# A change to a kernel

A Trainium2 kernel in Tile. Each change is traced through the code before it is run; then its result is given, and at the end why.

## The inputs

From the reference program:

~~~python
D_MODEL = 1024
BATCH = 1
SEQ = 256
DEPTH = 2
HEAD_DIM = 64
A_HEADS = 8
A_WIDTH = A_HEADS * HEAD_DIM
B_WIDTH = 512
C_GROUPS = 4
C_WIDTH = 512
D_HEADS = 8
D_WIDTH = D_HEADS * HEAD_DIM
MOBA_BLOCK = 256
MOBA_TOPK = 3
MOBA_Q_CHUNK = 128
CONV_K = 31
SGU_CHUNK = 128
SB_Q_BLOCK = 128
D_FF = 2816
ROPE_THETA = 10000.0
RMS_EPS = 1e-6
LN_EPS = 1e-5
N_EVEN = (DEPTH + 1) // 2
N_ODD = DEPTH // 2
AB_IN = 3 * A_WIDTH + 2 * B_WIDTH
CD_IN = 2 * C_WIDTH + 3 * D_WIDTH
kernel_name = "hybrid_moba_conv_gmlp_stickbreak_trunk"
_first_inputs = setup_inputs
_narrow_inputs = setup_inputs
_drawn_inputs = setup_inputs
def setup_inputs(seed: int = 0) -> dict:
    key = jax.random.key(seed)
    ks = jax.random.split(key, 17)
    f32 = jnp.float32
    nrm = lambda k, shape, s: jax.random.normal(k, shape, f32) * s
    return {
        'x': jax.random.normal(ks[0], (BATCH, SEQ, D_MODEL), f32),
        'norm_g': 1.0 + nrm(ks[1], (DEPTH, 6, D_MODEL), 0.02),
        'ffn_w_gate': nrm(ks[2], (DEPTH, 2, D_MODEL, D_FF), D_MODEL ** -0.5),
        'ffn_w_up': nrm(ks[3], (DEPTH, 2, D_MODEL, D_FF), D_MODEL ** -0.5),
        'ffn_w_down': nrm(ks[4], (DEPTH, 2, D_FF, D_MODEL), D_FF ** -0.5),
        'ab_w_in': nrm(ks[5], (N_EVEN, D_MODEL, AB_IN), D_MODEL ** -0.5),
        'ab_w_out': nrm(ks[6], (N_EVEN, A_WIDTH + B_WIDTH, D_MODEL), (A_WIDTH + B_WIDTH) ** -0.5),
        'conv_w': nrm(ks[7], (N_EVEN, CONV_K, B_WIDTH), CONV_K ** -0.5),
        'conv_b': nrm(ks[8], (N_EVEN, B_WIDTH), 0.02),
        'conv_ln_g': 1.0 + nrm(ks[9], (N_EVEN, B_WIDTH), 0.02),
        'conv_ln_b': nrm(ks[10], (N_EVEN, B_WIDTH), 0.02),
        'cd_w_in': nrm(ks[11], (N_ODD, D_MODEL, CD_IN), D_MODEL ** -0.5),
        'cd_w_out': nrm(ks[12], (N_ODD, C_WIDTH + D_WIDTH, D_MODEL), (C_WIDTH + D_WIDTH) ** -0.5),
        'sgu_ln_g': 1.0 + nrm(ks[13], (N_ODD, C_WIDTH), 0.02),
        'sgu_ln_b': nrm(ks[14], (N_ODD, C_WIDTH), 0.02),
        'sgu_w': nrm(ks[15], (N_ODD, C_GROUPS, SGU_CHUNK, SGU_CHUNK), SGU_CHUNK ** -0.5),
        'sgu_b': 1.0 + nrm(ks[16], (N_ODD, C_GROUPS, SGU_CHUNK), 0.02),
    }
def setup_inputs(seed=0):
    import zlib
    import numpy as np
    out = dict(_first_inputs(seed))
    spreads = {}
    factors = {}
    for name, (base, spread) in spreads.items():
        noise = np.random.default_rng([zlib.crc32(name.encode()), seed]).standard_normal(out[name].shape)
        drawn = base * np.exp(spread * noise) if base else spread * noise
        out[name] = __import__('jax').numpy.asarray(drawn.astype(out[name].dtype))
    for name, factor in factors.items():
        out[name] = (out[name] * factor).astype(out[name].dtype)
    return out
def setup_inputs(seed=0):
    out = dict(_narrow_inputs(seed))
    wider = {'conv_ln_g': 3.53, 'conv_ln_b': 3.83, 'sgu_ln_g': 12.0, 'sgu_ln_b': 12.0, 'sgu_b': 9.97}
    for name, times in wider.items():
        mean = out[name].mean()
        out[name] = (mean + times * (out[name] - mean)).astype(out[name].dtype)
    return out
def setup_inputs(seed=0):
    import zlib
    import numpy as np
    out = dict(_drawn_inputs(seed))
    spreads = {}
    factors = {}
    for name, (base, spread) in spreads.items():
        noise = np.random.default_rng([zlib.crc32(name.encode()), seed]).standard_normal(out[name].shape)
        drawn = base * np.exp(spread * noise) if base else spread * noise
        out[name] = __import__('jax').numpy.asarray(drawn.astype(out[name].dtype))
    for name, factor in factors.items():
        out[name] = (out[name] * factor).astype(out[name].dtype)
    return out
~~~

## The kernel

This version passes the check below.

~~~python
import math
from contextlib import ExitStack
import numpy as np
import concourse.bass as bass
import concourse.tile as tile
from concourse import mybir
from concourse._compat import with_exitstack
F32 = mybir.dt.float32
F32R = mybir.dt.float32r
BF16 = mybir.dt.bfloat16
AF = mybir.ActivationFunctionType
ALU = mybir.AluOpType
AX = mybir.AxisListType
P = 128
D = 1024
KD = D // P
FF = 2816
FC = 256
NFC = FF // FC
NH = 8
HD = 64
CW = 512
TAPS = 31
PAD = TAPS - 1
NEG = -1e30
PRE_SCALE = 1.0 / 32.0
NW = 9
NRAW = 5
LAG = 2.4
PAIRS = ((2, 3), (5, 6), (8, 9))
SIDE, EARLY = 13, 5
C_ID, C_ONES, C_MEAN, C_CAUSW, C_ROPE, C_MNEG, C_MSTRICT = 0, 128, 256, 384, 512, 768, 1024
C_KEEP, C_END = 768, 1280
def f32v(ap):
    return ap.bitcast(F32)
@with_exitstack
def trunk(ctx, tc, x, norm_g, w_gate, w_up, w_down, ab_in, ab_out, conv_w, conv_b, conv_g, conv_bb,
          cd_in, cd_out, sgu_g, sgu_b, sgu_w, sgu_bs, consts, out):
    nc = tc.nc
    cp = ctx.enter_context(tc.tile_pool(name="cp", bufs=1))
    wp = ctx.enter_context(tc.tile_pool(name="wp", bufs=1))
    sp = ctx.enter_context(tc.tile_pool(name="sp", bufs=1))
    pp = ctx.enter_context(tc.tile_pool(name="pp", bufs=1, space=bass.MemoryType.PSUM))
    def ps_acc(name, t):
        return pp.tile([P, 512], F32, tag=f"acc{t}", name=name, bufs=2)
    def ps_mm(name):
        return pp.tile([P, 512], F32, tag="mm", name=name, bufs=2)
    def ps_tr(name):
        return pp.tile([P, 512], F32, tag="tr", name=name, bufs=2)
    xs = [cp.tile([P, D], F32, name=f"x{t}") for t in range(2)]
    cst = cp.tile([P, C_KEEP], F32, name="cst")
    ident = cst[:, C_ID:C_ID + P]
    ones = cst[:, C_ONES:C_ONES + P]
    meanw = cst[:, C_MEAN:C_MEAN + P]
    causw = cst[:, C_CAUSW:C_CAUSW + P]
    mhalf = cp.tile([P, 1], F32, name="mhalf")
    nc.gpsimd.memset(mhalf, -0.5)
    early = cp.tile([P, 1], F32, name="early")
    nc.scalar.activation(early, mhalf, AF.Silu)
    def prep(loads, name):
        return split_raw(load(loads, name), name)
    def load(loads, name):
        raw = wp.tile([P, 2048], F32, tag="raw", name=f"raw_{name}", bufs=NRAW)
        for dst, src in loads(raw):
            nc.sync.dma_start(dst, src)
        return raw
    def split_raw(raw, name):
        units = []
        for u in range(2):
            hi = wp.tile([P, 1024], F32R, tag="hi", name=f"hi{u}_{name}", bufs=NW)
            lo = wp.tile([P, 1024], F32R, tag="lo", name=f"lo{u}_{name}", bufs=NW)
            r = raw[:, u * 1024:(u + 1) * 1024]
            nc.scalar.activation(hi, r, AF.Copy)
            nc.vector.tensor_tensor(lo, r, f32v(hi), op=ALU.subtract)
            units.append((hi, lo))
        return units
    def halves(t):
        return [(xs[t][:, o:o + 512], x[0, t * P:(t + 1) * P, o:o + 512]) for o in (0, 512)]
    def prep_gu(l, j, c):
        units = []
        for half in range(2):
            def loads(raw):
                v = raw.rearrange("p (k g f) -> p k g f", k=4, g=2)
                rows = slice(half * 512, half * 512 + 512)
                cols = slice(c * FC, (c + 1) * FC)
                if (l, j, c) == (0, 0, 0):
                    pairs = [(v[:, k:k + 2, g, :], w[l, j, half * 512 + k * P:half * 512 + (k + 2) * P, cols].rearrange("(k p) f -> p k f", p=P))
                             for k in (0, 2) for g, w in ((0, w_gate), (1, w_up))]
                    return pairs[:2] + halves(1) + pairs[2:] if half == 0 else pairs
                return [(v[:, :, g, :], w[l, j, rows, cols].rearrange("(k p) f -> p k f", p=P))
                        for g, w in ((0, w_gate), (1, w_up))]
            units += prep(loads, f"gu{l}{j}_{c}_{half}")
        return [(hi[:, o:o + 512], lo[:, o:o + 512]) for hi, lo in units for o in (0, 512)]
    def load_block(l, j, c, half):
        def loads(raw):
            v = raw.rearrange("p (k g f) -> p k g f", k=4, g=2)
            return [(v[:, :, g, :], w[l, j, half * 512:half * 512 + 512, c * FC:(c + 1) * FC].rearrange("(k p) f -> p k f", p=P))
                    for g, w in ((0, w_gate), (1, w_up))]
        return load(loads, f"b{l}{j}_{c}_{half}")
    def prep_in(w, c, name):
        units = []
        for half in range(2):
            def loads(raw):
                v = raw.rearrange("p (k f) -> p k f", k=4)
                return [(v, w[0, half * 512:half * 512 + 512, c * 512:(c + 1) * 512].rearrange("(k p) f -> p k f", p=P))]
            units += prep(loads, f"{name}_{c}_{half}")
        return [(hi[:, o:o + 512], lo[:, o:o + 512]) for hi, lo in units for o in (0, 512)]
    def prep_rows(w, r0, name):
        def loads(raw):
            v = raw.rearrange("p (k f) -> p k f", k=2)
            return [(v, w[r0:r0 + 256, :].rearrange("(k p) f -> p k f", p=P))]
        return prep(loads, name)
    def mm3(ps, xh, xl, wh, wl, first, last):
        nc.tensor.matmul(ps, xh, wh, start=first, stop=False)
        nc.tensor.matmul(ps, xh, wl, start=False, stop=False)
        nc.tensor.matmul(ps, xl, wh, start=False, stop=last)
    def transposes(src, name, n=4):
        ps = ps_tr(name)
        for i in range(n):
            nc.tensor.transpose(ps[:, i * P:(i + 1) * P], src[:, i * P:(i + 1) * P], ident)
        return ps
    def split(ps, hi, lo):
        nc.scalar.activation(hi, ps, AF.Copy)
        nc.vector.tensor_tensor(lo, ps, f32v(hi), op=ALU.subtract)
    def xT_tiles(t, name):
        hi = sp.tile([P, KD, P], F32R, tag=f"xh{t}", name=f"xh{t}_{name}")
        lo = sp.tile([P, KD, P], F32R, tag=f"xl{t}", name=f"xl{t}_{name}")
        return hi, lo
    def in_turn(dst, src):
        tc.keep_in_program_order(nc.sync.dma_start(dst, src))
    def row_of(row, n):
        return bass.AP(tensor=row.tensor, offset=row.offset, ap=[[0, P], [1, n]])
    def g_row(l, i):
        g = sp.tile([P, D], F32, tag="g", name=f"g{l}_{i}", bufs=1)
        in_turn(g, row_of(norm_g[l, i], D))
        return g
    def rstd_of(s, eps, name):
        v = sp.tile([P, 2], F32, tag="rv", name=f"v_{name}", bufs=4)
        nc.vector.tensor_scalar(v[:, 0:1], s[:, 0:1], s[:, 1:2], eps, op0=ALU.add, op1=ALU.add)
        nc.gpsimd.tensor_tensor(v[:, 1:2], v[:, 0:1], mhalf, op=ALU.pow)
        return v[:, 1:2]
    def ffn_norm(t, gi, name, r=None):
        hi, lo = xT_tiles(t, name)
        if r is None:
            s = sp.tile([P, 2], F32, tag="rs", name=f"s2_{name}{t}", bufs=4)
            for j in range(2):
                junk = sp.tile([P, 512], F32, tag="y", name=f"j2{j}_{name}{t}", bufs=2)
                nc.scalar.activation(junk, xs[t][:, j * 512:(j + 1) * 512], AF.Square, scale=PRE_SCALE, accum_out=s[:, j:j + 1])
            r = rstd_of(s, 1e-6, f"p{name}{t}")
        whole = []
        for j in range(2):
            y = sp.tile([P, 512], F32, tag="y", name=f"y{j}_{name}{t}", bufs=2)
            nc.scalar.activation(y, xs[t][:, j * 512:(j + 1) * 512], AF.Copy, scale=r)
            ps = transposes(y, f"xT{j}_{name}{t}")
            a = sp.tile([P, 512], F32, tag="tok", name=f"a{j}_{name}{t}", bufs=4)
            gk = gT[:, gi * KD + 4 * j:gi * KD + 4 * j + 4, None].to_broadcast([P, 4, P])
            nc.vector.tensor_tensor(a.rearrange("p (a b) -> p a b", b=P), ps.rearrange("p (a b) -> p a b", b=P), gk, op=ALU.mult)
            split(a, hi[:, 4 * j:4 * j + 4].rearrange("p a b -> p (a b)"), lo[:, 4 * j:4 * j + 4].rearrange("p a b -> p (a b)"))
            whole.append(a)
        return hi, lo, None, whole
    def pre_norm(t, gi, name):
        s = sp.tile([P, 2], F32, tag="rs", name=f"s2_{name}{t}", bufs=4)
        hi, lo = xT_tiles(t, name) if gi else [sp.tile([P, KD, P], F32R, tag=tag, name=f"{tag}_{name}{t}", bufs=1) for tag in (("S1", "S2"), ("S3", "tg"))[t]]
        for j in range(2):
            ps = transposes(xs[t][:, j * 512:(j + 1) * 512], f"xT{j}_{name}{t}")
            y = sp.tile([P, 512], F32, tag="y", name=f"y{j}_{name}{t}", bufs=2)
            gk = gT[:, gi * KD + 4 * j:gi * KD + 4 * j + 4, None].to_broadcast([P, 4, P])
            nc.vector.tensor_tensor(y.rearrange("p (a b) -> p a b", b=P), ps.rearrange("p (a b) -> p a b", b=P), gk, op=ALU.mult)
            split(y, hi[:, 4 * j:4 * j + 4].rearrange("p a b -> p (a b)"), lo[:, 4 * j:4 * j + 4].rearrange("p a b -> p (a b)"))
        for j in range(2):
            c = slice(j * 512, (j + 1) * 512)
            junk = sp.tile([P, 512], F32, tag="y", name=f"j2{j}_{name}{t}", bufs=2)
            nc.scalar.activation(junk, xs[t][:, c], AF.Square, scale=PRE_SCALE, accum_out=s[:, j:j + 1])
        return hi, lo, rstd_of(s, 1e-6, f"p{name}{t}"), None
    def post_norm(t, acc, g, half, name, last=False):
        sc = PRE_SCALE * (2.0 if half else 1.0)
        eps = 1e-6 * (4.0 if half else 1.0)
        s = sp.tile([P, 2], F32, tag="rs", name=f"s1_{name}{t}", bufs=4)
        tg = sp.tile([P, D], F32, tag="tg", name=f"tg_{name}{t}", bufs=1)
        for j in range(2):
            junk = sp.tile([P, 512], F32, tag="y", name=f"j1{j}_{name}{t}", bufs=2)
            nc.scalar.activation(junk, acc[j], AF.Square, scale=sc, accum_out=s[:, j:j + 1])
        r = rstd_of(s, eps, f"q{name}{t}")
        for j in range(2):
            nc.vector.tensor_tensor(tg[:, j * 512:(j + 1) * 512], acc[j], g[:, j * 512:(j + 1) * 512], op=ALU.mult)
        n = 4 if last else 2
        for j in range(n):
            c = slice(j * D // n, (j + 1) * D // n)
            nc.vector.scalar_tensor_tensor(xs[t][:, c], tg[:, c], r, xs[t][:, c], op0=ALU.mult, op1=ALU.add)
            if last:
                nc.sync.dma_start(out[0, t * P:(t + 1) * P, c], xs[t][:, c])
    def rows_product(t, acc, hi, lo, kts, units, first, last):
        for j in range(2):
            for i, kt in enumerate(kts):
                wh, wl = units[i]
                mm3(acc[j], hi[:, kt, :], lo[:, kt, :], wh[:, j * 512:(j + 1) * 512], wl[:, j * 512:(j + 1) * 512],
                    first and i == 0, last and i == len(kts) - 1)
    def ffn(l, j, pre, tail, hooks=()):
        gu_u, dn_u, hT, acc = {}, {}, {}, {}
        def both(_, c):
            gu_u[c] = prep_gu(l, j, c)
            if 1 not in pre:
                pre[1] = pre_norm(1, 0, "l0f0")
            ps = [ps_mm(f"gu{l}{j}_{t}_{c}") for t in range(2)]
            for u in range(0, KD, 2):
                for t in range(2):
                    for k in (u, u + 1):
                        mm3(ps[t], pre[t][0][:, k, :], pre[t][1][:, k, :], *gu_u[c][k], k == 0, k == KD - 1)
            for t in range(2):
                gated(t, c, ps[t])
            if (l, j, c) == (0, 0, 0):
                for t in range(2):
                    pre[t] = ffn_norm(t, 0, "l0n", pre[t][2])
        def GU(t, c):
            if c not in gu_u:
                gu_u[c] = prep_gu(l, j, c)
            hi, lo = pre[t][0:2]
            ps = ps_mm(f"gu{l}{j}_{t}_{c}")
            for k in range(KD):
                wh, wl = gu_u[c][k]
                mm3(ps, hi[:, k, :], lo[:, k, :], wh, wl, k == 0, k == KD - 1)
            gated(t, c, ps)
        def gated(t, c, ps):
            r = pre[t][2]
            sg = sp.tile([P, FC], F32, tag="p", name=f"sg{l}{j}_{t}_{c}", bufs=2)
            nc.scalar.activation(sg, ps[:, 0:FC], AF.Silu, scale=1.0 if r is None else r)
            h = sp.tile([P, FC], F32, tag="pts", name=f"h{l}{j}_{t}_{c}", bufs=2)
            if r is None:
                nc.vector.tensor_tensor(h, ps[:, FC:2 * FC], sg, op=ALU.mult)
            else:
                nc.vector.scalar_tensor_tensor(h, ps[:, FC:2 * FC], r, sg, op0=ALU.mult, op1=ALU.mult)
            hT[t, c] = h
        def T(t, c):
            h = hT[t, c]
            ps = transposes(h, f"hT{l}{j}_{t}_{c}", 2)
            d = sp.tile([P, 4, P], F32R, tag=("qT", "kT")[t], name=f"hs{l}{j}_{t}_{c}", bufs=2)
            hi, lo = d[:, 0:2, :], d[:, 2:4, :]
            split(ps[:, 0:FC], hi.rearrange("p a b -> p (a b)"), lo.rearrange("p a b -> p (a b)"))
            hT[t, c] = (hi, lo)
        def Dn(t, c):
            if c not in dn_u:
                dn_u[c] = prep_rows(w_down[l, j], c * FC, f"dn{l}{j}_{c}")
            if c == 0:
                acc[t] = [ps_acc(f"f{l}{j}_{t}_{i}", t) for i in range(2)]
            hi, lo = hT[t, c]
            rows_product(t, acc[t], hi, lo, (0, 1), dn_u[c], c == 0, c == NFC - 1)
            if c == NFC - 1:
                tail(t, acc[t])
        first = (l, j) == (0, 0)
        pairs = PAIRS
        S = {}
        def sums():
            (a11, a12), (a21, a22) = pre[0][3], pre[1][3]
            for n, dst, x, y, op in ((1, a22, a21, a22, ALU.add), (3, a21, a11, a21, ALU.subtract),
                                     (2, a11, a22, a11, ALU.subtract), (4, a12, a12, a11, ALU.subtract)):
                nc.vector.tensor_tensor(dst, x, y, op=op)
                d = sp.tile([P, 8, P], F32R, tag=f"S{n}" if n < 4 else "tg", name=f"S{n}_{l}{j}", bufs=1)
                split(dst, d[:, 0:4].rearrange("p a b -> p (a b)"), d[:, 4:8].rearrange("p a b -> p (a b)"))
                S[n] = (d[:, 0:4], d[:, 4:8])
        def block(t, half):
            return [pre[t][i][:, 4 * half:4 * half + 4] for i in range(2)]
        W = {}
        def product(ps, A, units, first, last):
            for k in range(4):
                wh, wl = units[k // 2]
                o = slice(k % 2 * 512, k % 2 * 512 + 512)
                tc_skip = dict(skip_group_check=True)
                nc.tensor.matmul(ps, A[0][:, k, :], wh[:, o], start=first and k == 0, stop=False, **tc_skip)
                nc.tensor.matmul(ps, A[0][:, k, :], wl[:, o], start=False, stop=False, **tc_skip)
                nc.tensor.matmul(ps, A[1][:, k, :], wh[:, o], start=False, stop=k == 3, **tc_skip)
        def M(i, a):
            b = a + 1
            n = f"{l}{j}_{a}"
            if i == 0:
                if not S:
                    sums()
                w = W[a] = {}
                w["m"] = sp.tile([P, 2, 512], F32, tag="cacc", name=f"m{n}")
                w["u"] = sp.tile([P, 2, 512], F32, tag="hpad", name=f"u{n}")
                w["b11"] = load_block(l, j, a, 0)
                units = split_raw(w["b11"], f"b11_{n}")
                w["b22"] = load_block(l, j, b, 1)
                w["b12"] = load_block(l, j, b, 0)
                w["X"] = ps_mm(f"gX{n}")
                product(w["X"], block(0, 0), units, True, False)
                nc.scalar.activation(w["m"][:, 0], w["X"], AF.Copy)
                return
            w = W[a]
            m1, m5, u1, u2 = w["m"][:, 0], w["m"][:, 1], w["u"][:, 0], w["u"][:, 1]
            if i == 1:
                nc.vector.tensor_tensor(w["b12"], w["b22"], w["b12"], op=ALU.subtract)
                nc.vector.tensor_tensor(w["b11"], w["b12"], w["b11"], op=ALU.add)
                units = split_raw(w["b11"], f"t2_{n}")
                w["b21"] = load_block(l, j, a, 1)
                w["Y"] = ps_mm(f"gY{n}")
                product(w["Y"], S[2], units, True, False)
                nc.vector.tensor_tensor(u1, w["Y"], m1, op=ALU.add)
            elif i == 2:
                units = split_raw(w["b21"], f"b21_{n}")
                product(w["X"], block(0, 1), units, False, True)
                gated(0, a, w["X"])
            elif i == 3:
                units = split_raw(w["b12"], f"t3_{n}")
                product(w["Y"], S[3], units, False, False)
                nc.vector.tensor_tensor(u2, w["Y"], m1, op=ALU.add)
            elif i == 4:
                nc.vector.tensor_tensor(w["b12"], w["b22"], w["b11"], op=ALU.subtract)
                units = split_raw(w["b12"], f"t1_{n}")
                w["X2"] = ps_mm(f"gX2{n}")
                product(w["X2"], S[1], units, True, False)
                nc.scalar.activation(m5, w["X2"], AF.Copy)
                nc.vector.tensor_tensor(u2, u2, m5, op=ALU.add)
                gated(1, b, u2)
            elif i == 5:
                nc.vector.tensor_tensor(w["b21"], w["b21"], w["b11"], op=ALU.subtract)
                units = split_raw(w["b21"], f"t4_{n}")
                product(w["Y"], block(1, 1), units, False, True)
                c = sp.tile([P, 512], F32, tag="va", name=f"c21_{n}", bufs=2)
                nc.vector.tensor_tensor(c, w["Y"], m1, op=ALU.add)
                gated(1, a, c)
            else:
                units = split_raw(w["b22"], f"b22_{n}")
                product(w["X2"], S[4], units, False, True)
                c = sp.tile([P, 512], F32, tag="va", name=f"c12_{n}", bufs=2)
                nc.vector.tensor_tensor(c, w["X2"], u1, op=ALU.add)
                gated(0, b, c)
        inside = {c for pair in pairs for c in pair}
        e = NFC - 1
        G = [(both, 0, 0), (both, 0, 1)] if first else [(GU, 0, 0), (GU, 0, 1), (T, 0, 0), (Dn, 0, 0), (GU, 1, 0), (GU, 1, 1)]
        for c in range(2, e):
            if c not in inside:
                G.append((both, 0, c))
            elif (c, c + 1) in pairs:
                G.extend((M, i, c) for i in range(7))
        G.append((GU, 0, e))
        makes = {2: (0, 0), 4: (1, 1), 5: (1, 0), 6: (0, 1)}
        price = {M: 1.0, GU: 2.0, both: 4.0, T: 0.1, Dn: 1.0}
        total = sum(price[f] for f, _, _ in G if f not in (T, Dn)) + 2
        seq, made, turned_, clock, gone, downs = [], [], [], 0.0, 0.0, 0
        def emit(f, t, c, cost):
            nonlocal clock
            seq.append((f, t, c))
            clock += cost
        hold = False
        def settle():
            nonlocal downs
            while True:
                if made and clock - made[0][0] >= 0.9:
                    _, t, c = made.pop(0)
                    emit(T, t, c, 0.1)
                    turned_.append((clock, t, c))
                elif [x for x in turned_ if not (hold and x[1])] and clock - turned_[0][0] >= 0.4 and downs < gone * 2 * NFC / total - LAG:
                    x = [x for x in turned_ if not (hold and x[1])][0]
                    turned_.remove(x)
                    _, t, c = x
                    emit(Dn, t, c, 1.0)
                    downs += 1
                else:
                    return
        for f, t, c in G:
            if f in (T, Dn):
                emit(f, t, c, price[f])
                made[:] = [m for m in made if m[1:] != (t, c)]
                downs += f is Dn
                continue
            emit(f, t, c, price[f])
            gone += price[f]
            hold = hold or (f, t, c) == (M, 6, pairs[-1][0])
            if f is both:
                made += [(clock, 0, c), (clock, 1, c)]
            elif f is GU:
                made.append((clock, t, c))
            elif t in makes:
                made.append((clock, makes[t][0], c + makes[t][1]))
            if (f, t, c) not in ((GU, 0, e), (GU, 0, 0)) and (first or (f, t, c) != (GU, 0, 1)):
                settle()
        late = [(T, t, c) for _, t, c in made if (t, c) != (0, e)]
        rest = [(t, c) for _, t, c in turned_] + [(t, c) for _, t, c in made if (t, c) != (0, e)]
        zero, one = [(Dn, t, c) for t, c in rest if t == 0], [(Dn, t, c) for t, c in rest if t == 1]
        seq += late + zero + [(T, 0, e)] + one[:-2] + [(Dn, 0, e), (GU, 1, e)] + one[-2:-1] + [(T, 1, e)] + one[-1:] + [(Dn, 1, e)]
        hooks = dict(hooks)
        for i, (f, t, c) in enumerate(seq):
            if i in hooks:
                hooks[i]()
            f(t, c)
    def in_proj(t, c, units, pre, name):
        hi, lo = pre[t][0:2]
        ps = ps_mm(f"{name}_{t}_{c}")
        for k in range(KD):
            mm3(ps, hi[:, k, :], lo[:, k, :], units[k][0], units[k][1], k == 0, k == KD - 1)
        return ps
    def tok(name, bufs=4):
        return sp.tile([P, 512], F32, tag="tok", name=name, bufs=bufs)
    turns = [(0, 0), (0, 1), (1, 0), (1, 1)] + [(t, ci) for ci in (2, 3, 4) for t in range(2)]
    def even_mixer(pre, tail):
        nm = "ab"
        units, oT = {}, {}
        order = [4, 3, 0, 1, 2]
        sg, qT, kT, va = {}, {}, {}, {}
        hpad = sp.tile([P, 4, PAD + 256], F32, tag="hpad", name="hpad")
        nc.gpsimd.memset(hpad[:, :, 256:256 + PAD], 0.0)
        cacc = sp.tile([P, 4, 256], F32, tag="cacc", name="cacc")
        cs = {}
        def rope_tables(t):
            cs[t] = sp.tile([P, P], F32, tag="cs", name=f"cs{t}", bufs=2)
            nc.vector.tensor_scalar(cs[t], cst[:, C_ROPE + t * P:C_ROPE + (t + 1) * P], pre[t][2], None, op0=ALU.mult)
        def rope(t, ps, name):
            v = ps.rearrange("p (h d) -> p h d", d=HD)
            t1 = tok(f"t1_{name}{t}")
            t2 = tok(f"t2_{name}{t}")
            t1v = t1.rearrange("p (h d) -> p h d", d=HD)
            t2v = t2.rearrange("p (h d) -> p h d", d=HD)
            c = cs[t][:, None, 0:HD].to_broadcast([P, NH, HD])
            s0 = cs[t][:, None, HD:HD + 32].to_broadcast([P, NH, 32])
            s1 = cs[t][:, None, HD + 32:2 * HD].to_broadcast([P, NH, 32])
            nc.vector.tensor_tensor(t1v, v, c, op=ALU.mult)
            nc.vector.tensor_tensor(t2v[:, :, 0:32], v[:, :, 32:64], s0, op=ALU.mult)
            nc.vector.tensor_tensor(t2v[:, :, 32:64], v[:, :, 0:32], s1, op=ALU.mult)
            nc.vector.tensor_tensor(t1, t1, t2, op=ALU.add)
            pt = transposes(t1, f"rT_{name}{t}")
            d = sp.tile([P, 4, P], F32, tag=name, name=f"{name}{t}", bufs=2)
            nc.scalar.activation(d.rearrange("p a b -> p (a b)"), pt, AF.Copy, scale=0.125 if name == "qT" else 1.0)
            return d
        def attention(t):
            oh, ol = xT_tiles(t, "oT")
            oT[t] = (oh, ol)
            nk = t + 1
            hb = 4 // nk
            w = nk * P
            po = ps_acc(f"po{t}", 0)
            nc.tensor.matmul(po, idb, zb, start=True, stop=False, skip_group_check=True)
            for b in range(NH // hb):
                s = ps_mm(f"s{t}_{b}")
                sv = s.rearrange("p (h k) -> p h k", k=w)
                mk = mneg[:, P - t * P:2 * P].rearrange("p (o k) -> p o k", o=1).to_broadcast([P, hb, w])
                nc.tensor.matmul(sv, idb, mk, start=True, stop=False, skip_group_check=True)
                heads = [2 * (b * hb % 4 + i) + b * hb // 4 for i in range(hb)]
                for i, h in enumerate(heads):
                    r = slice((h % 2) * HD, (h % 2) * HD + HD)
                    for a in range(nk):
                        nc.tensor.matmul(sv[:, i, a * P:(a + 1) * P], qT[t][r, h // 2, :], kT[a][r, h // 2, :],
                                         start=False, stop=True, skip_group_check=True)
                mx = sp.tile([P, 12], F32, tag="mx", name=f"mx{t}_{b}", bufs=3)
                nc.vector.tensor_reduce(mx[:, 0:hb], sv, axis=AX.X, op=ALU.max, negate=True)
                p = sp.tile([P, 512], F32, tag="p", name=f"p{t}_{b}", bufs=2)
                pv = p.rearrange("p (h k) -> p h k", k=w)
                for i in range(hb):
                    nc.scalar.activation(pv[:, i, :], sv[:, i, :], AF.Exp, bias=mx[:, i:i + 1], accum_out=mx[:, 4 + i:5 + i])
                nc.vector.reciprocal(mx[:, 8:8 + hb], mx[:, 4:4 + hb])
                nc.vector.tensor_tensor(pv, pv, mx[:, 8:8 + hb, None].to_broadcast([P, hb, w]), op=ALU.mult)
                pt = transposes(p, f"pT{t}_{b}")
                pts = sp.tile([P, 512], F32, tag="pts", name=f"pts{t}_{b}", bufs=2)
                nc.scalar.activation(pts, pt, AF.Copy)
                for i, h in enumerate(heads):
                    for a in range(nk):
                        nc.tensor.matmul(po[(h % 2) * HD:(h % 2) * HD + HD, (h // 2) * P:(h // 2 + 1) * P], va[a][:, h * HD:(h + 1) * HD],
                                         pts[:, (i * nk + a) * P:(i * nk + a + 1) * P], start=False, stop=(a == nk - 1), skip_group_check=True)
            split(po, oh[:, 0:4].rearrange("p a b -> p (a b)"), ol[:, 0:4].rearrange("p a b -> p (a b)"))
        side = sp.tile([P, 4, 256], F32, tag="tg", name="cside", bufs=1)
        def side_taps(taps, lo, hi):
            for j in taps:
                for i in range(2):
                    c = slice(2 * i, 2 * i + 2)
                    total = side[:, c, lo:hi]
                    y = total if j == 0 else sp.tile([P, 2, 256], F32, tag="y", name=f"cy{j}_{i}_{lo}", bufs=2)[:, :, 0:hi - lo]
                    nc.gpsimd.tensor_tensor(y, hpad[:, c, PAD - j + lo:PAD - j + hi], cwT[:, c, j:j + 1].to_broadcast([P, 2, hi - lo]), op=ALU.mult)
                    if j > 0:
                        nc.gpsimd.tensor_tensor(total, total, y, op=ALU.add)
        def conv():
            side_taps(range(EARLY), 0, P)
            side_taps(range(EARLY, SIDE), 0, 2 * P)
            pc = [ps_acc(f"conv{i}", 1) for i in range(2)]
            for j in range(SIDE, TAPS):
                for i in range(4):
                    src = hpad[:, i, PAD - j:PAD - j + 256]
                    acc = pc[i // 2][:, (i % 2) * 256:(i % 2) * 256 + 256]
                    if j == SIDE:
                        nc.vector.tensor_scalar(acc, src, cwT[:, i, j:j + 1], cvec[:, i:i + 1], op0=ALU.mult, op1=ALU.add)
                    else:
                        nc.vector.scalar_tensor_tensor(acc, src, cwT[:, i, j:j + 1], acc, op0=ALU.mult, op1=ALU.add)
            for i in range(2):
                c = slice(2 * i, 2 * i + 2)
                nc.vector.tensor_tensor(cacc[:, c, :], pc[i].rearrange("p (a b) -> p a b", a=2), side[:, c, :], op=ALU.add)
        def conv_norm():
            pm = ps_tr("cmean")
            for i in range(4):
                nc.tensor.matmul(pm[:, 0:256], meanw, cacc[:, i, :], start=(i == 0), stop=(i == 3))
            nc.vector.tensor_tensor(cacc, cacc, pm[:, None, 0:256].to_broadcast([P, 4, 256]), op=ALU.subtract)
            sq = sp.tile([P, 4, 256], F32, tag="tg", name="csq", bufs=1)
            nc.scalar.activation(sq, cacc, AF.Square)
            pvr = ps_tr("cvar")
            for t in range(2):
                for i in range(4):
                    nc.tensor.matmul(pvr[:, 64 * t:64 * t + 1], sq[:, i, (1 - t) * P:(2 - t) * P], meanw[:, 0:1], start=(i == 0), stop=(i == 3))
            pb = ps_tr("crstd")
            for t in range(2):
                v = sp.tile([P, 2], F32, tag="rv", name=f"cv{t}", bufs=4)
                nc.vector.tensor_scalar(v[:, 0:1], pvr[:, 64 * t:64 * t + 1], 1e-5, None, op0=ALU.add)
                nc.gpsimd.tensor_tensor(v[:, 1:2], v[:, 0:1], mhalf, op=ALU.pow)
                dg = sp.tile([P, P], F32, tag="dg", name=f"dg{t}", bufs=2)
                nc.vector.tensor_scalar(dg, ident, v[:, 1:2], None, op0=ALU.mult)
                nc.tensor.matmul(pb[:, (1 - t) * P:(2 - t) * P], ones, dg, start=True, stop=True)
            nc.vector.tensor_tensor(cacc, cacc, pb[:, None, 0:256].to_broadcast([P, 4, 256]), op=ALU.mult)
            for i in range(4):
                nc.scalar.activation(cacc[:, i, :], cacc[:, i, :], AF.Silu, bias=cvec[:, 8 + i:9 + i], scale=cvec[:, 4 + i:5 + i])
            for t in range(2):
                oh, ol = oT[t]
                src = cacc[:, :, (1 - t) * P:(2 - t) * P]
                nc.scalar.activation(oh[:, 4:8, :], src, AF.Copy)
                nc.vector.tensor_tensor(ol[:, 4:8, :], src, f32v(oh[:, 4:8, :]), op=ALU.subtract)
        def evac(t, ci, ps):
            if ci == 0:
                sg[t] = tok(f"sg{t}")
                nc.scalar.activation(sg[t], ps, AF.Sigmoid, scale=pre[t][2])
            elif ci == 1:
                h = tok(f"hc{t}")
                nc.vector.scalar_tensor_tensor(h, ps, pre[t][2], sg[t], op0=ALU.mult, op1=ALU.mult)
                pt = transposes(h, f"hcT{t}")
                nc.scalar.activation(hpad[:, :, (1 - t) * P:(2 - t) * P], pt.rearrange("p (a b) -> p a b", b=P), AF.Copy)
            elif ci == 2:
                rope_tables(t)
                qT[t] = rope(t, ps, "qT")
            elif ci == 3:
                kT[t] = rope(t, ps, "kT")
            else:
                va[t] = sp.tile([P, 512], F32, tag="va", name=f"va{t}", bufs=2)
                nc.scalar.activation(va[t], ps, AF.Copy, scale=pre[t][2])
        ow = []
        def proj(t, ci):
            if ci not in units:
                units[ci] = prep_in(ab_in, order[ci], nm)
            evac(t, ci, in_proj(t, ci, units[ci], pre, nm))
        def out_proj(t):
            if not ow:
                ow.extend(prep_rows(ab_out[0], 256 * i, f"abo{i}") for i in range(4))
            acc = [ps_acc(f"m0_{t}_{i}", t) for i in range(2)]
            for i in range(4):
                rows_product(t, acc, oT[t][0], oT[t][1], (2 * i, 2 * i + 1), ow[i], i == 0, i == 3)
            tail(t, acc)
        for t, ci in turns:
            proj(t, ci)
            if (t, ci) == (1, 0):
                side_taps(range(EARLY), P, 2 * P)
            if ci == 4:
                attention(t)
        conv()
        conv_norm()
        for t in range(2):
            out_proj(t)
    def odd_mixer(pre, tail):
        nm = "cd"
        units, oT = {}, {}
        order = [2, 3, 4, 1, 0]
        qT, kT, vs = {}, {}, {}
        gb = sp.tile([P, 2, 512], F32, tag="hpad", name="sgu_gb")
        lng, lnb = gb[:, 0, :], gb[:, 1, :]
        for dst, src in ((lng, sgu_g), (lnb, sgu_b)):
            row = src[0]
            in_turn(dst, row_of(row, 512))
        both = sp.tile([P, 2, 512], F32, tag="cacc", name="vl")
        vl = [both[:, t, :] for t in range(2)]
        def oT_of(t):
            if t not in oT:
                oT[t] = xT_tiles(t, "oT2")
            return oT[t]
        def headsT(t, ps, sc, name):
            s = tok(f"tk_{name}{t}")
            nc.scalar.activation(s, ps, AF.Copy, scale=sc)
            pt = transposes(s, f"sT_{name}{t}")
            d = sp.tile([P, 4, P], F32, tag=name, name=f"s{name}{t}", bufs=2)
            nc.vector.tensor_copy(d.rearrange("p a b -> p (a b)"), pt)
            return d
        def stick(t):
            oh, ol = oT_of(t)
            po = ps_acc(f"so{t}", 0)
            nc.tensor.matmul(po, idb, zb, start=True, stop=False, skip_group_check=True)
            nk = t + 1
            w = nk * P
            hb = 4 // nk
            for b in range(NH // hb):
                heads = [2 * (b * hb % 4 + i) + b * hb // 4 for i in range(hb)]
                z = ps_mm(f"z{t}_{b}")
                zv = z.rearrange("p (h k) -> p h k", k=w)
                nc.tensor.matmul(zv, idb, mstrict[:, None, 0:w].to_broadcast([P, hb, w]), start=True, stop=False, skip_group_check=True)
                for i, h in enumerate(heads):
                    r = slice((h % 2) * HD, (h % 2) * HD + HD)
                    for a in range(nk):
                        nc.tensor.matmul(zv[:, i, a * P:(a + 1) * P], qT[t][r, h // 2, :], kT[t - a][r, h // 2, :],
                                         start=False, stop=True, skip_group_check=True)
                G = sp.tile([P, 512], F32, tag="p", name=f"G{t}_{b}", bufs=2)
                nc.scalar.activation(G, z, AF.Sigmoid, scale=-1.0)
                A = tok(f"A{t}_{b}")
                nc.scalar.activation(A, z, AF.Sigmoid)
                C = sp.tile([P, 512], F32, tag="pts", name=f"C{t}_{b}", bufs=2)
                for i in range(hb):
                    c = slice(i * w, (i + 1) * w)
                    nc.vector.tensor_tensor_scan(C[:, c], G[:, c], ones[:, 0:1].to_broadcast([P, w]), 1.0, ALU.mult, ALU.mult)
                Av = A.rearrange("p (h k) -> p h k", k=w)
                Cv = C.rearrange("p (h k) -> p h k", k=w)
                nc.vector.tensor_tensor(Av[:, :, 1:w], Av[:, :, 1:w], Cv[:, :, 0:w - 1], op=ALU.mult)
                pt = transposes(A, f"aT{t}_{b}")
                AT = tok(f"AT{t}_{b}")
                nc.scalar.activation(AT, pt, AF.Copy)
                for i, h in enumerate(heads):
                    for a in range(nk):
                        nc.tensor.matmul(po[(h % 2) * HD:(h % 2) * HD + HD, (h // 2) * P:(h // 2 + 1) * P], vs[t - a][:, h * HD:(h + 1) * HD],
                                         AT[:, (i * nk + a) * P:(i * nk + a + 1) * P], start=False, stop=(a == nk - 1), skip_group_check=True)
            split(po, oh[:, 4:8].rearrange("p a b -> p (a b)"), ol[:, 4:8].rearrange("p a b -> p (a b)"))
        def evac(t, ci, ps):
            r = pre[t][2]
            if ci == 0:
                r8 = sp.tile([P, 1], F32, tag="r8", name=f"r8_{t}", bufs=2)
                nc.vector.tensor_scalar(r8, r, 0.125, None, op0=ALU.mult)
                qT[t] = headsT(t, ps, r8, "qT")
            elif ci == 1:
                kT[t] = headsT(t, ps, r, "kT")
            elif ci == 2:
                vs[t] = sp.tile([P, 512], F32, tag="va", name=f"sv{t}", bufs=2)
                nc.scalar.activation(vs[t], ps, AF.Copy, scale=r)
            elif ci == 3:
                v = tok(f"gv{t}")
                nc.scalar.activation(v, ps, AF.Gelu_apprx_tanh, scale=r)
                st = sp.tile([P, 8], F32, tag="bn", name=f"bn{t}", bufs=2)
                nc.vector.bn_stats(st[:, 0:6], v)
                mv = sp.tile([P, 4], F32, tag="mv", name=f"mv{t}", bufs=2)
                nc.vector.bn_aggr(mv[:, 0:2], st[:, 0:6])
                nc.vector.tensor_scalar(mv[:, 2:3], mv[:, 1:2], 1e-5, None, op0=ALU.add)
                nc.gpsimd.tensor_tensor(mv[:, 3:4], mv[:, 2:3], mhalf, op=ALU.pow)
                nc.vector.tensor_scalar(v, v, mv[:, 0:1], mv[:, 3:4], op0=ALU.subtract, op1=ALU.mult)
                nc.vector.tensor_tensor(v, v, lng, op=ALU.mult)
                nc.vector.tensor_tensor(vl[t], v, lnb, op=ALU.add)
            else:
                u = tok(f"gu{t}")
                nc.scalar.activation(u, ps, AF.Gelu_apprx_tanh, scale=r)
                pm = ps_acc(f"mix{t}", 0)
                for g in range(4):
                    nc.tensor.matmul(pm[:, g * P:(g + 1) * P], swT[:, g, :], vl[t][:, g * P:(g + 1) * P], start=True, stop=True)
                for g in range(4):
                    c = slice(g * P, (g + 1) * P)
                    nc.vector.scalar_tensor_tensor(u[:, c], pm[:, c], sbT[:, g:g + 1], u[:, c], op0=ALU.add, op1=ALU.mult)
                oh, ol = oT_of(t)
                pt = transposes(u, f"ocT{t}")
                split(pt, oh[:, 0:4].rearrange("p a b -> p (a b)"), ol[:, 0:4].rearrange("p a b -> p (a b)"))
        ow = []
        def proj(t, ci):
            if ci not in units:
                units[ci] = prep_in(cd_in, order[ci], nm)
            evac(t, ci, in_proj(t, ci, units[ci], pre, nm))
        def out_proj(t):
            if not ow:
                ow.extend(prep_rows(cd_out[0], 256 * i, f"cdo{i}") for i in range(4))
            acc = [ps_acc(f"m1_{t}_{i}", t) for i in range(2)]
            for i in range(4):
                rows_product(t, acc, oT[t][0], oT[t][1], (2 * i, 2 * i + 1), ow[i], i == 0, i == 3)
            tail(t, acc)
        for t, ci in turns:
            proj(t, ci)
        for t in range(2):
            stick(t)
        for t in range(2):
            out_proj(t)
    zb = cp.tile([P, 512], BF16, name="zb")
    nc.vector.memset(zb, 0.0)
    warm = ps_tr("warm")
    for i in range(8):
        nc.tensor.matmul(warm, zb[:, 0:P], zb, start=True, stop=True)
    nc.scalar.dma_start(cst[:, 0:P], consts[:, 0:P])
    gT = cp.tile([P, 6 * KD], F32, name="gT")
    gt_sb = sp.tile([6 * KD, P], F32, tag="gt", name="gt_sb", bufs=1)
    def g_rows(n):
        return gt_sb[n * KD:(n + 1) * KD], norm_g[n // 3, 2 * (n % 3)].rearrange("(k p) -> k p", p=P)
    def g_columns(n0, n1):
        pt = ps_tr(f"gT{n0}")
        nc.tensor.transpose(pt[:, 0:KD * n1], gt_sb[0:KD * n1], ident[0:KD * n1, 0:KD * n1])
        nc.vector.tensor_copy(gT[:, KD * n0:KD * n1], pt[:, KD * n0:KD * n1])
    nc.scalar.dma_start(*g_rows(0))
    for dst, src in halves(0):
        nc.sync.dma_start(dst, src)
    g_columns(0, 1)
    pre = {0: pre_norm(0, 0, "l0f0")}
    idb = cp.tile([P, P], BF16, name="idb")
    nc.vector.tensor_copy(idb, ident)
    mneg = cp.tile([P, 2 * P], BF16, name="mneg")
    mstrict = cp.tile([P, 2 * P], BF16, name="mstrict")
    cwT = cp.tile([P, 4, TAPS], F32, name="cwT")
    cvec = cp.tile([P, 12], F32, name="cvec")
    swT = cp.tile([P, 4, P], F32, name="swT")
    sbT = cp.tile([P, 4], F32, name="sbT")
    small = {}
    def small_loads():
        for n in range(1, 6):
            in_turn(*g_rows(n))
        in_turn(cst[:, P:C_KEEP], consts[:, P:C_KEEP])
        masks = sp.tile([P, 512], F32, tag="tok", name="masks", bufs=4)
        in_turn(masks[:, 0:C_END - C_KEEP], consts[:, C_KEEP:C_END])
        nc.gpsimd.tensor_copy(mneg, masks[:, 0:2 * P])
        nc.gpsimd.tensor_copy(mstrict, masks[:, 2 * P:4 * P])
        small["cw"] = sp.tile([P, 512], F32, tag="tok", name="cw_sb", bufs=4)
        in_turn(small["cw"][0:TAPS, :], conv_w[0])
        small["cv"] = sp.tile([12, P], F32, tag="dg", name="cv_sb", bufs=2)
        for i, vv in enumerate((conv_b, conv_g, conv_bb)):
            in_turn(small["cv"][4 * i:4 * i + 4], vv[0].rearrange("(a b) -> a b", b=P))
        small["sw"] = sp.tile([P, 4, P], F32, tag="tok", name="sw_sb", bufs=4)
        in_turn(small["sw"], sgu_w[0].rearrange("g t s -> t g s"))
        small["sb"] = sp.tile([4, P], F32, tag="dg", name="sbt_sb", bufs=2)
        in_turn(small["sb"], sgu_bs[0])
    def small_weights():
        cw_sb, cv_sb, sw_sb, sbt_sb = (small[k] for k in ("cw", "cv", "sw", "sb"))
        pt = ps_tr("cwT_ps")
        for i in range(4):
            nc.tensor.transpose(pt[:, i * 32:i * 32 + TAPS], cw_sb[0:TAPS, i * P:(i + 1) * P], ident[0:TAPS, 0:TAPS])
        nc.tensor.transpose(pt[:, P:P + 12], cv_sb, ident[0:12, 0:12])
        nc.vector.tensor_copy(cwT, pt[:, 0:P].rearrange("p (i j) -> p i j", j=32)[:, :, 0:TAPS])
        nc.vector.tensor_copy(cvec, pt[:, P:P + 12])
        pt = ps_tr("swT_ps")
        for g in range(4):
            nc.tensor.transpose(pt[:, g * P:(g + 1) * P], sw_sb[:, g, :], ident)
        nc.vector.tensor_tensor(swT, pt.rearrange("p (g t) -> p g t", t=P), causw[:, None, :].to_broadcast([P, 4, P]), op=ALU.mult)
        pt = ps_tr("sbT_ps")
        nc.tensor.transpose(pt[:, 0:4], sbt_sb, ident[0:4, 0:4])
        nc.vector.tensor_copy(sbT, pt[:, 0:4])
    state = {"pre": pre}
    def tail_of(l, i_post, half, nxt, name):
        gp = {}
        def tail(t, acc):
            if not gp:
                gp["post"] = g_row(l, i_post)
            post_norm(t, acc, gp["post"], half, name, last=nxt is None)
            if nxt is not None:
                norm = pre_norm if nxt[1] == 2 else ffn_norm
                state.setdefault("next", {})[t] = norm(t, 3 * nxt[0] + nxt[1] // 2, name)
        return tail
    def step(run, *args):
        run(*args)
        state["pre"] = state.pop("next", None)
    for l in range(2):
        step(ffn, l, 0, state["pre"], tail_of(l, 1, True, (l, 2), f"l{l}m"), ((14, small_loads), (28, lambda: g_columns(1, 6))) if l == 0 else ())
        if l == 0:
            small_weights()
        step(even_mixer if l == 0 else odd_mixer, state["pre"], tail_of(l, 3, False, (l, 4), f"l{l}f1"))
        step(ffn, l, 1, state["pre"], tail_of(l, 5, True, (1, 0) if l == 0 else None, f"l{l + 1}f0"))
def constants():
    c = np.zeros((P, C_END), np.float32)
    i = np.arange(P)
    c[:, C_ID:C_ID + P] = np.eye(P)
    c[:, C_ONES:C_ONES + P] = 1.0
    c[:, C_MEAN:C_MEAN + P] = 1.0 / CW
    c[:, C_CAUSW:C_CAUSW + P] = i[:, None] >= i[None, :]
    c[:, C_MNEG + P:C_MNEG + 2 * P] = np.where(i[None, :] >= i[:, None], 0.0, NEG)
    c[:, C_MSTRICT:C_MSTRICT + P] = np.where(i[None, :] > i[:, None], 0.0, NEG)
    inv = np.float32(10000.0) ** (-np.arange(0, HD, 2, dtype=np.float32) / np.float32(HD))
    for t in range(2):
        ang = (t * P + P - 1 - i).astype(np.float32)[:, None] * inv[None, :].astype(np.float32)
        cos, sin = np.cos(ang), np.sin(ang)
        c[:, C_ROPE + t * P:C_ROPE + (t + 1) * P] = np.concatenate([cos, cos, -sin, sin], axis=1)
    return c
_INS = ['x', 'norm_g', 'ffn_w_gate', 'ffn_w_up', 'ffn_w_down', 'ab_w_in', 'ab_w_out', 'conv_w', 'conv_b', 'conv_ln_g', 'conv_ln_b',
        'cd_w_in', 'cd_w_out', 'sgu_ln_g', 'sgu_ln_b', 'sgu_w', 'sgu_b']
TURNED = {'x': (1,), 'sgu_w': (2, 3), 'sgu_b': (2,)}
def turned(a, axes):
    for ax in axes:
        s = a.shape
        a = np.flip(a.reshape(s[:ax] + (s[ax] // P, P) + s[ax + 1:]), ax + 1).reshape(s)
    return a
def kernel(**inputs):
    import concourse.bacc as _bacc
    from concourse.bass_utils import run_bass_kernel_spmd as _run
    nc = _bacc.Bacc("TRN2", target_bir_lowering=False, num_devices=1)
    arrays, args = {}, []
    for name in _INS + ['consts']:
        a = constants() if name == 'consts' else np.asarray(inputs[name])
        if name in TURNED:
            a = turned(a, TURNED[name])
        a = np.ascontiguousarray(a)
        arrays[f"in_{name}_dram"] = a
        args.append(nc.dram_tensor(f"in_{name}_dram", a.shape, mybir.dt.from_np(a.dtype), kind="ExternalInput").ap())
    args.append(nc.dram_tensor("out_0_dram", (1, 256, D), F32, kind="ExternalOutput").ap())
    with tile.TileContext(nc) as tc:
        trunk(tc, *args)
    r = _run(nc, [arrays], core_ids=[0])
    return np.ascontiguousarray(turned(r.results[0]["out_0_dram"], (1,)))
~~~

## The check

Each version is built for the chip and then run in the instruction-level simulator with its race detector on. The run must end, and the outputs must be finite and agree with the reference within bounds. A version can fail by a data race, a semaphore race, a deadlock, NaN or inf, wrong values, a read of memory that it has not written, or a refusal by the build. The simulator fills memory that was never written with NaN and refuses most reads of bytes that still belong to an earlier tile. Tile gives a tile its slot at its first write; tiles of one tag take their slots in the order in which the code first writes them, while other ready work may be reordered; a deadlock over slots is found when the kernel is built.

## Change 1, to the kernel above

~~~diff
--- before.py
+++ after.py
@@ -139,31 +139,18 @@
         nc.vector.tensor_scalar(v[:, 0:1], s[:, 0:1], s[:, 1:2], eps, op0=ALU.add, op1=ALU.add)
         nc.gpsimd.tensor_tensor(v[:, 1:2], v[:, 0:1], mhalf, op=ALU.pow)
         return v[:, 1:2]
-    def ffn_norm(t, gi, name, r=None):
-        hi, lo = xT_tiles(t, name)
-        if r is None:
-            s = sp.tile([P, 2], F32, tag="rs", name=f"s2_{name}{t}", bufs=4)
-            for j in range(2):
-                junk = sp.tile([P, 512], F32, tag="y", name=f"j2{j}_{name}{t}", bufs=2)
-                nc.scalar.activation(junk, xs[t][:, j * 512:(j + 1) * 512], AF.Square, scale=PRE_SCALE, accum_out=s[:, j:j + 1])
-            r = rstd_of(s, 1e-6, f"p{name}{t}")
+    def pre_norm(t, gi, name):
+        ffn = gi % 3 != 1
+        s = sp.tile([P, 2], F32, tag="rs", name=f"s2_{name}{t}", bufs=4)
+        hi, lo = xT_tiles(t, name) if not ffn else [sp.tile([P, KD, P], F32R, tag=tag, name=f"{tag}_{name}{t}", bufs=1) for tag in (("S1", "S2"), ("S3", "tg"))[t]]
         whole = []
         for j in range(2):
-            y = sp.tile([P, 512], F32, tag="y", name=f"y{j}_{name}{t}", bufs=2)
-            nc.scalar.activation(y, xs[t][:, j * 512:(j + 1) * 512], AF.Copy, scale=r)
-            ps = transposes(y, f"xT{j}_{name}{t}")
-            a = sp.tile([P, 512], F32, tag="tok", name=f"a{j}_{name}{t}", bufs=4)
-            gk = gT[:, gi * KD + 4 * j:gi * KD + 4 * j + 4, None].to_broadcast([P, 4, P])
-            nc.vector.tensor_tensor(a.rearrange("p (a b) -> p a b", b=P), ps.rearrange("p (a b) -> p a b", b=P), gk, op=ALU.mult)
-            split(a, hi[:, 4 * j:4 * j + 4].rearrange("p a b -> p (a b)"), lo[:, 4 * j:4 * j + 4].rearrange("p a b -> p (a b)"))
-            whole.append(a)
-        return hi, lo, None, whole
-    def pre_norm(t, gi, name):
-        s = sp.tile([P, 2], F32, tag="rs", name=f"s2_{name}{t}", bufs=4)
-        hi, lo = xT_tiles(t, name) if gi else [sp.tile([P, KD, P], F32R, tag=tag, name=f"{tag}_{name}{t}", bufs=1) for tag in (("S1", "S2"), ("S3", "tg"))[t]]
-        for j in range(2):
             ps = transposes(xs[t][:, j * 512:(j + 1) * 512], f"xT{j}_{name}{t}")
-            y = sp.tile([P, 512], F32, tag="y", name=f"y{j}_{name}{t}", bufs=2)
+            if ffn:
+                y = sp.tile([P, 512], F32, tag="tok", name=f"a{j}_{name}{t}", bufs=4)
+                whole.append(y)
+            else:
+                y = sp.tile([P, 512], F32, tag="y", name=f"y{j}_{name}{t}", bufs=2)
             gk = gT[:, gi * KD + 4 * j:gi * KD + 4 * j + 4, None].to_broadcast([P, 4, P])
             nc.vector.tensor_tensor(y.rearrange("p (a b) -> p a b", b=P), ps.rearrange("p (a b) -> p a b", b=P), gk, op=ALU.mult)
             split(y, hi[:, 4 * j:4 * j + 4].rearrange("p a b -> p (a b)"), lo[:, 4 * j:4 * j + 4].rearrange("p a b -> p (a b)"))
@@ -171,7 +158,18 @@
             c = slice(j * 512, (j + 1) * 512)
             junk = sp.tile([P, 512], F32, tag="y", name=f"j2{j}_{name}{t}", bufs=2)
             nc.scalar.activation(junk, xs[t][:, c], AF.Square, scale=PRE_SCALE, accum_out=s[:, j:j + 1])
-        return hi, lo, rstd_of(s, 1e-6, f"p{name}{t}"), None
+        return hi, lo, rstd_of(s, 1e-6, f"p{name}{t}"), whole
+    def normed(t, pre, name):
+        hi, lo = xT_tiles(t, name)
+        dg = sp.tile([P, P], F32, tag="dg", name=f"dg_{name}{t}", bufs=2)
+        nc.vector.tensor_scalar(dg, ident, pre[2], None, op0=ALU.mult)
+        ps = ps_tr(f"r_{name}{t}")
+        nc.tensor.matmul(ps[:, 0:P], ones, dg, start=True, stop=True)
+        for j, a in enumerate(pre[3]):
+            v = a.rearrange("p (a b) -> p a b", b=P)
+            nc.vector.tensor_tensor(v, v, ps[:, None, 0:P].to_broadcast([P, 4, P]), op=ALU.mult)
+            split(a, hi[:, 4 * j:4 * j + 4].rearrange("p a b -> p (a b)"), lo[:, 4 * j:4 * j + 4].rearrange("p a b -> p (a b)"))
+        return hi, lo, None, pre[3]
     def post_norm(t, acc, g, half, name, last=False):
         sc = PRE_SCALE * (2.0 if half else 1.0)
         eps = 1e-6 * (4.0 if half else 1.0)
@@ -208,9 +206,11 @@
                         mm3(ps[t], pre[t][0][:, k, :], pre[t][1][:, k, :], *gu_u[c][k], k == 0, k == KD - 1)
             for t in range(2):
                 gated(t, c, ps[t])
-            if (l, j, c) == (0, 0, 0):
-                for t in range(2):
-                    pre[t] = ffn_norm(t, 0, "l0n", pre[t][2])
+            if first and c == 1:
+                renorm()
+        def renorm():
+            for t in range(2):
+                pre[t] = normed(t, pre[t], f"n{l}{j}")
         def GU(t, c):
             if c not in gu_u:
                 gu_u[c] = prep_gu(l, j, c)
@@ -220,6 +220,8 @@
                 wh, wl = gu_u[c][k]
                 mm3(ps, hi[:, k, :], lo[:, k, :], wh, wl, k == 0, k == KD - 1)
             gated(t, c, ps)
+            if (t, c) == (1, 1):
+                renorm()
         def gated(t, c, ps):
             r = pre[t][2]
             sg = sp.tile([P, FC], F32, tag="p", name=f"sg{l}{j}_{t}_{c}", bufs=2)
@@ -727,8 +729,7 @@
                 gp["post"] = g_row(l, i_post)
             post_norm(t, acc, gp["post"], half, name, last=nxt is None)
             if nxt is not None:
-                norm = pre_norm if nxt[1] == 2 else ffn_norm
-                state.setdefault("next", {})[t] = norm(t, 3 * nxt[0] + nxt[1] // 2, name)
+                state.setdefault("next", {})[t] = pre_norm(t, 3 * nxt[0] + nxt[1] // 2, name)
         return tail
     def step(run, *args):
         run(*args)
~~~

### Trace

1. The diff, hunk by hunk.
- `ffn_norm` goes. `pre_norm` gains `ffn = gi % 3 != 1`, takes tags "S1", "S2" (t=0) or "S3", "tg" (t=1) when `ffn` holds, and takes its gain-scaled tiles from tag "tok" (bufs=4), collecting them in `whole`.
- `pre_norm` now returns `whole` rather than None.
- New `normed`: `xh`/`xl` tiles, a "dg" tile, a "tr" PSUM bank, a matmul of `ones` by `dg`, an in-place multiply of each tok tile, and a split.
- `both`: the renormalisation moves from after c=0 to after c=1 and goes through `renorm`.
- `GU` calls `renorm()` at (t, c) == (1, 1).
- `tail_of` always calls `pre_norm`.

2. Which `gi` values take which branch? The tails give 3*nxt[0] + nxt[1]//2. (0,2) gives 1, (0,4) gives 2, (1,0) gives 3, (1,2) gives 4, (1,4) gives 5, and the opening calls give 0. The values 1 and 4 feed the mixers and are the ones with remainder 1. The mixers therefore still get `xT_tiles` and a real r in slot 2, as `pre[t][2]` in `evac` needs. The FFNs get unnormalised halves, r and two tok tiles per t. The classification is right.

3. Can the "tok" slots run out? An FFN's two `pre_norm` calls hold 2 + 2 = 4 tiles, all four slots, until `sums()` has read them. At a mixer's tail the mixer's own tok tiles (sg, h, t1, t2, or s, v, u, A, AT) have had their last reads before `out_proj`. At the tail of FFN (0,1) the current four were last read in `sums()`, at the first M, long before Dn(0, 10). Inside the FFN, `gated` uses "p" and "pts", and `T` uses "qT"/"kT", so nothing asks for a fifth. `small_loads` asks for three tok tiles at seq index 14. The order of `seq` is untouched by the diff, so whether the first M comes before 14 is as it was, and it needs a look at the list (step 6).

4. Do "S1", "S2", "S3" and "tg" collide? The shape is 8*128 four-byte elements, 4096 bytes per partition, equal to the `d` tiles of `sums` and to `tg` of `post_norm`. At a tail, `post_norm(0)` takes "tg" and is done with it after the update of xs. `pre_norm(0)` takes S1 and S2, `post_norm(1)` takes "tg" again, and `pre_norm(1)` then takes "tg" for lo. The previous owner's last reader precedes each first write. Between `pre_norm(1)` and `renorm` only GU, T and Dn run (in the first FFN, `both`), and none takes "tg". `sums()` takes S1, S2, S3 and "tg" after `renorm`, when the last reader of the unnormalised halves (GU(1,1), or `both` c=1) has been issued. No cycle shows.

5. Does the arithmetic of `normed` hold? `dg` is ident scaled per partition by r, so dg[k, m] = r[k] for k = m. The matmul gives out[p, m] = sum over k of ones[k, p]*dg[k, m] = r[m], a row of r in every partition. The tok tile is [feature, (block, token)], so multiplying by r[token] is right. Both operands are F32 and the output takes 128 of the bank's 512 columns. The VectorE multiply has one PSUM input, within the Trainium skill's PSUM limit of one tensor input from there. This is right provided `ones` holds 1.0, so who writes `ones`, and when?

6. `ones = cst[:, C_ONES:C_ONES + P]` is columns 128 to 255 of `cst`. The writers of `cst` are these:
- `nc.scalar.dma_start(cst[:, 0:P], consts[:, 0:P])`, before the first FFN, covers columns 0 to 127 only.
- `in_turn(cst[:, P:C_KEEP], consts[:, P:C_KEEP])` covers columns 128 to 767, inside `small_loads`.
`small_loads` is a hook of the first FFN at index 14: `((14, small_loads), (28, ...))`. Building `seq` for l=0, j=0 by hand: G starts (both,0,0), (both,0,1). emit(both,0,0) puts it at index 0 with clock 4.0, and `made` gets two entries stamped 4.0. In `settle`, clock - 4.0 = 0, less than 0.9, and `turned_` is empty, so it returns. emit(both,0,1) is therefore index 1. At index 1, `if first and c == 1: renorm()` runs `normed(0, ...)` and `normed(1, ...)`, each issuing `nc.tensor.matmul(ps[:, 0:P], ones, dg, start=True, stop=True)`. Thirteen places later `small_loads` issues the only DMA into those columns.

7. Could the load be moved ahead of the matmul? The read stands first in program order, so tracking makes the DMA a write after a read and holds it behind the matmul. `in_turn` also pins the load's place. Could `cst` share bytes with something already written? It is a single tile of pool "cp" with bufs=1, held for the whole kernel, and nothing else writes columns 128 to 255. `consts` in DRAM is full, but nothing has copied it. The matmul takes its whole stationary operand from bytes never written, on every schedule. In the kernel before the change, `ones` is first read in `conv_norm`, after the first FFN, and `ffn_norm` needed only `ident`.

8. What would follow if the read were let through: the unwritten bytes are NaN, the PSUM row is NaN, both halves of each `a` become NaN, and the rest of the trunk with them.

9. Remaining places. "dg" has two slots: `renorm` at index 1 uses both and frees them before `cv_sb` and `sbt_sb` are loaded at index 14, and in later FFNs no holder is left. On the tok question of step 3, after index 1 `settle` can emit at most a few T and Dn before (M,0,2): the T's for c=0 are ready, while `downs < gone*22/total - 2.4` limits the Dn's. `sums()` therefore comes well before 14. The "tr" banks of `normed` are read by two multiplies and released. In the later FFNs `ones` has been loaded, so those calls are sound.

10. Weighing. Tags, slots, shapes and algebra close. One fault stands and is certain: at seq index 1 of the first FFN the matmul in `normed` reads `cst` columns 128 to 255, whose only write comes at index 14. The forecast is failure by a read of never-written memory, with NaN as its consequence.

Verdict before the run: it reads memory that it has not written, or goes out of bounds (chance of passing: 3 in 100).

### Result

The version read memory that it had not written, or went out of bounds.

~~~text
RuntimeError: Attempt to read data for sbuf tensor cst_69 (id: 8) accessed memory that's uninitialized
~~~

## Trying a fix

Step 6 found this fault: the named tensor `cst_69` is the `cst` tile, and the uninitialized bytes are its `ones` columns, 128 to 255. The repair here loads them before index 1: the opening DMA takes both identity and ones, and `small_loads` starts at `C_MEAN`.

~~~diff
--- before.py
+++ after.py
@@ -667,5 +667,5 @@
     for i in range(8):
         nc.tensor.matmul(warm, zb[:, 0:P], zb, start=True, stop=True)
-    nc.scalar.dma_start(cst[:, 0:P], consts[:, 0:P])
+    nc.scalar.dma_start(cst[:, 0:C_MEAN], consts[:, 0:C_MEAN])
     gT = cp.tile([P, 6 * KD], F32, name="gT")
     gt_sb = sp.tile([6 * KD, P], F32, tag="gt", name="gt_sb", bufs=1)
@@ -693,5 +693,5 @@
         for n in range(1, 6):
             in_turn(*g_rows(n))
-        in_turn(cst[:, P:C_KEEP], consts[:, P:C_KEEP])
+        in_turn(cst[:, C_MEAN:C_KEEP], consts[:, C_MEAN:C_KEEP])
         masks = sp.tile([P, 512], F32, tag="tok", name="masks", bufs=4)
         in_turn(masks[:, 0:C_END - C_KEEP], consts[:, C_KEEP:C_END])
~~~

Columns 0 to 255 are then written before any transpose or `normed` matmul, and columns 256 to 767 still arrive before `small_weights` and the mixers. No tile or slot is added. The four tok tiles, the S tags and "tg" are free again after `sums()`. What remains is a second fault in the new normalisation that the first one hid, such as slots at a tail or accuracy; the recount finds none. Chance of passing: 89 in 100.

The patched version passed the check.

The run confirms that loading columns 128 to 255 with the identity cures the fault in the simulator; the patched version was not run on a chip. The change is kept whole, and no order is added. The forecast errs in "the S tags and "tg" are free again after `sums()`": `sums()` itself writes S1, S2, S3 and "tg", and the M products read them later, `S[4]` last at `(M, 6, 8)`.

## Why change 1 failed

The rule comes from the code and the message: a read placed in program order before the only write of its bytes gets unwritten bytes, and dependency tracking then holds the write behind the read. Before the change, `conv_norm` was the first reader of `ones`, after the hooked load.

A chip would be harmed too: the product equals r only if `ones` is 1.0, and nothing in the failing version has put it there by then. This is read from the code; the failing version was not run on a chip.

The trace in hindsight. The forecast was right. Steps 6 and 7 decided it: the two writers of `cst`, the reader at index 1 and the load at index 14, 13 places later, all recount correctly. Step 9 also holds: after `both` at c = 1 the two T's for c = 0 take indices 2 and 3, so the first M, with `sums()`, is at index 4, before the three tok loads. Step 8 (NaN onward) is not run, since the simulator stopped at the read. The patched version keeps the tags, slots and algebra of steps 2 to 5, and its pass settles those doubts for the simulator only.

To carry over. When a change makes an early phase use a slice of a constants tile that is loaded in parts, list the writers of exactly those columns and compare their place, hooks included, with the new first read.
